# A change to a kernel

A Trainium2 kernel in Tile. Each change is traced through the code before it is run; then its result is given, and at the end why.

## The inputs

From the reference program:

~~~python
D_MODEL = 2048
BATCH = 1
SEQ = 256
DEPTH = 2
DEC_BATCH = 8
DEC_SEQ = 4
PAST_LEN = 2048
PAGE_SIZE = 128
S5_WIDTH = D_MODEL // 2
CONV_WIDTH = D_MODEL - S5_WIDTH
S5_GROUP_CH = 16
S5_GROUPS = S5_WIDTH // S5_GROUP_CH
S5_STATE = 64
IN_COLS = S5_WIDTH + 2 * CONV_WIDTH
CONV_K = 31
D_FF = (11 * D_MODEL) // 4
FFN_K = 3
PE_DIM = 256
LN_EPS = 1e-5
DT_MIN = 1e-3
DT_MAX = 1e-1
ALPHA = (2.0 * DEPTH) ** 0.25
BETA = (8.0 * DEPTH) ** -0.25
kernel_name = "hymba_s5_conformer_convffn_deepnorm_step"
~~~

The reference program's inputs, by name, type and shape:

~~~text
x_prompt: float32 [1, 256, 2048]
x_sample: float32 [8, 4, 2048]
state_s5_re: float32 [2, 8, 64, 64]
state_s5_im: float32 [2, 8, 64, 64]
cache_conv: float32 [2, 8, 30, 1024]
cache_ffn_conv: float32 [2, 8, 2, 11264]
p_prompt: float32 [2, 1, 256, 256]
p_sample: float32 [2, 8, 4, 256]
w_in: float32 [2, 2048, 3072]
s5_lam_re: float32 [2, 64, 64]
s5_lam_im: float32 [2, 64, 64]
s5_log_dt: float32 [2, 64]
s5_b_re: float32 [2, 64, 64, 16]
s5_b_im: float32 [2, 64, 64, 16]
s5_c_re: float32 [2, 64, 16, 64]
s5_c_im: float32 [2, 64, 16, 64]
s5_d: float32 [2, 64, 16]
s5_w_glu: float32 [2, 1024, 1024]
conv_w: float32 [2, 31, 1024]
conv_b: float32 [2, 1024]
conv_ln_g: float32 [2, 1024]
conv_ln_b: float32 [2, 1024]
w_out: float32 [2, 2048, 2048]
ln1_g: float32 [2, 2048]
ln1_b: float32 [2, 2048]
ffn_w_up: float32 [2, 2048, 11264]
ffn_conv_w: float32 [2, 3, 11264]
ffn_conv_b: float32 [2, 11264]
ffn_w_down: float32 [2, 5632, 2048]
ln2_g: float32 [2, 2048]
ln2_b: float32 [2, 2048]
pe_w: float32 [2, 256, 2048]
pe_w_gate: float32 [2, 2048, 2048]
ln3_g: float32 [2, 2048]
ln3_b: float32 [2, 2048]
~~~

## The kernel

This version passes the check below. Parts that the changes do not touch are left out, as marked.

~~~python
from contextlib import ExitStack
import concourse.bass as bass
import concourse.tile as tile
from concourse import mybir
from concourse.masks import make_identity
F32 = mybir.dt.float32
F32R = mybir.dt.float32r
I32 = mybir.dt.int32
AF = mybir.ActivationFunctionType
OP = mybir.AluOpType
P = 128
DM = 2048
KD = DM // P
SEQ = 256
NB = 8
NT = 4
TOK = SEQ + NB * NT
DEPTH = 2
# ... lines 19 to 23 left out
CVC = 8
# ... lines 25 to 30 left out
CW = 30 + SEQ + 1
CS = CK - 1 + NT + 1
CBW = CW + NB * CS
STW = CBW - 3
EW = 2 + SEQ + NB * 6
TG = TOK // 3
STEP = 4
NCH = TOK // STEP
UB = 8
SB = 8
SPLIT_AHEAD = 2
RAW_BUFS = 4
SUB_BUFS = 5
LO_BUFS = 4
RATE = (1.05, 0.9)
SETUP_RATE = 3
BANK = 1400.0
TICK = 2
U_LAG = 8000.0
BACK_LAG = 7000.0
LOAD_LAG = 8000.0
PS_LAG = 1500.0
PJ_LAG = 6000.0
Q_LAG = 3000.0
W1 = 8
MEAN = 4
B_LAG = 6000.0
M0_LAG = 8000.0
# ... lines 59 to 64 stand in the diff
NATIVE = 10
G_CUT = (32, 40, 64, 64)
U_AT = {1: [4], 2: [5], 3: [6], 4: [7]}
PRM = {}
_o = 0
for _n, _w in (("ln1_g", 16), ("ln1_b", 16), ("ln2_g", 16), ("ln2_b", 16),
               ("conv_b", 8), ("conv_ln_g", 8), ("conv_ln_b", 8), ("s5_d", 8),
               ("ffn_conv_w0", 88), ("ffn_conv_w1", 88), ("ffn_conv_w2", 88), ("ffn_conv_b", 88)):
    PRM[_n] = _o
    _o += _w
NPRM = _o
NMIX = PRM["ffn_conv_w0"]
EPARTS = ((0, 1), (2, 3, 4, 5), (6, 7), (8, 9), (10, 11, 12, 13), (14, 15))
def _order(mat, ms, ks, g):
    ms, ks = list(ms), list(ks)
    out = [(mat, k, m) for k in ks for m in ms[:g]]
    for m in ms[g:]:
        out += [(mat, k, m) for k in ks]
    return out
def layer_phases():
    ph = [("u0", _order("w_in", range(4), range(KD), 4))]
    for j in range(CVC):
        ph.append((f"p{j}", _order("w_in", [8 + j, 16 + j], range(KD), 0)))
        if j in U_AT:
            ph.append((f"v{j}", _order("w_in", U_AT[j], range(KD), 0)))
    ph.append(("g", _order("s5_w_glu", range(8), range(8), 4)))
    ph.append(("o", _order("w_out", range(KD), range(KD), 5)))
    for z, ms in enumerate(EPARTS[:3]):
        ph.append((f"e{z}", _order("pe_w", ms, range(PEK), 0)))
    j0 = 0
    for h, n in enumerate(FH):
        ms = [m for j in range(j0, j0 + n) for m in (j, FF + j)]
        ph.append((f"up{h}", _order("ffn_w_up", ms, range(KD), 5 if h == 0 else 0)))
# ... lines 98 to 101 left out
        ph.append((f"dn{h}", dn))
        j0 += n
    for z, ms in enumerate(EPARTS[3:]):
        ph.append((f"e{3 + z}", _order("pe_w", ms, range(PEK), 0)))
    ph.append(("pg", _order("pe_w_gate", range(KD), range(KD), 5)))
    return ph
PHASES = layer_phases()
NBLK = sum(len(b) for _, b in PHASES)
NUNIT = NBLK // UB
assert NUNIT * UB == NBLK
class Meter:
    def __init__(self, core, eng):
        self.core, self.eng = core, eng
    def __getattr__(self, name):
        f = getattr(self.eng, name)
        def call(out, *args, **kw):
# ... lines 118 to 122 left out
            self.core.dve_c = max(self.core.dve_c, self.core.pe_t) + cost
# ... lines 124 to 129 left out
        return self.t[ix[1]]
class Core:
    def __init__(self, tc, a, ctx):
        self.tc, self.nc, self.a, self.ctx = tc, tc.nc, a, ctx
        self.V = Meter(self, tc.nc.vector)
        self.pe_t = self.pe_l = self.dve_t = self.dve_c = 0.0
        self.freed = []
        self.scan = None
        self.rate = SETUP_RATE
        self.bg = []
        self.late, self.timed = [], []
        self.evq, self.ev_pos, self.acc_n = [], 0, 0
        self.lz, self.lz_n = None, 0
        self.pos = 0
        self.next_dma = 0
        self.next_hi = 0
        self.next_lo = 0
        self.raw = {}
# ... lines 148 to 153 stand in the diff
            u = self.next_dma
            t = self.wp.tile([P, UB * P], F32, tag="wraw", name="wraw", bufs=RAW_BUFS)
            self.nc.sync.dma_start(t, self.a["wts"][u])
            self.raw[u] = t
            self.next_dma += 1
    def stream_hi(self, upto):
        upto = min(upto, self.nblk // SB - 1)
        while self.next_hi <= upto:
            s = self.next_hi
            if s < NATIVE:
                self.stream_dma(s)
                self.sub[s] = [self.raw.pop(s)]
                self.next_hi += 1
                self.stream_dma(s + RAW_BUFS - 1)
                continue
            self.stream_dma(s + 1)
            hi = self.wp.tile([P, SB * P], F32R, tag="whi", name="whi", bufs=SUB_BUFS)
            self.nc.scalar.activation(hi, self.raw[s], AF.Copy)
            self.sub[s] = [hi]
            self.next_hi += 1
    def stream_lo(self, upto):
        upto = min(upto, self.nblk // SB - 1)
        while self.next_lo <= upto:
# ... lines 177 to 182 left out
            self.V.tensor_tensor(lo, self.raw.pop(s), self.sub[s][0].bitcast(F32), OP.subtract)
            self.sub[s].append(lo)
            self.next_lo += 1
            self.freed.append((s + RAW_BUFS, self.dve_c + FREE_LAG))
    def next_block(self):
        s, o = divmod(self.pos, SB)
        if o == 0:
# ... lines 190 to 193 left out
            self.sub.pop(s - 1, None)
        if o % TICK == 0:
            if s < NATIVE:
                self.need(2 * s + o // 4)
            self.tick()
        self.pos += 1
        return [w[:, o * P:(o + 1) * P] for w in self.sub[s]]
    def start(self, gen, rate):
        b = [gen, rate, 0.0]
        self.bg.append(b)
        return b
    def defer(self, n, fn):
        self.late.append([n, fn])
    def at(self, ns, fn):
        self.timed.append((self.pe_t + ns, fn))
    def run_timed(self, force=False):
        for x in list(self.timed):
# ... lines 211 to 216 stand in the diff
    def tick(self):
        for x in self.late:
            x[0] -= 1
        while self.late and self.late[0][0] <= 0:
            self.late.pop(0)[1]()
        while self.freed and self.freed[0][1] <= self.pe_t:
            self.stream_dma(self.freed.pop(0)[0])
        self.run_timed()
        if self.scan:
            self.scan[2] = min(self.scan[2] + self.rate * (self.pe_t - self.pe_l), BANK)
            while self.scan and self.scan[2] > 0 and self.step(self.scan):
                pass
        self.pe_l = self.pe_t
        for b in list(self.bg):
            if b is self.scan:
                continue
            b[2] = min(b[2] + b[1], 2 * b[1])
            while b[2] > 0 and self.step(b):
                pass
    def step(self, b):
        t = self.dve_t
        try:
            cost = next(b[0])
        except StopIteration:
            if b in self.bg:
                self.bg.remove(b)
            if b is self.scan:
                self.scan = None
            return False
        if cost is None:
            return False
        b[2] -= self.dve_t - t if b is self.scan else cost
        return True
    def finish(self, b):
        while b in self.bg:
            self.step(b)
            self.run_timed(True)
    def among(self, gens):
        while gens:
# ... lines 256 to 276 left out
    def need(self, k):
        while self.lz is not None and self.lz_n <= k + LOOK:
# ... lines 279 to 283 left out
    def acc_tile(self):
        while self.evq and self.evq[0][0] <= self.acc_n - 5:
            self.evict()
        self.acc_n += 1
        return self.ps.tile([P, 512], F32, tag="acc", name="acc", bufs=5)
    def evict(self):
        self.evq.pop(0)[1]()
# ... lines 291 to 296 left out
    def run(self, blocks, xs, evac, sums=None, wide=False):
# ... lines 298 to 300 left out
        for _, k, m in blocks:
# ... lines 302 to 306 left out
            if m not in accs:
                if wide and len(accs) == 4:
                    accs[m] = (1 << 30, self.ps.tile([P, 512], F32, tag="one", name="acc5", bufs=1))
                else:
                    t = self.acc_tile()
                    accs[m] = (self.acc_n, t)
            out = accs[m][1][:, :TOK]
            n = seen[m]
            first, last = n == 0, n == tot[m] - 1
            if len(w) == 1:
                self.pe_t += 485.0
                nc.tensor.matmul(out, w[0], self.x32[k], start=first, stop=last)
            else:
                xh, xl = xs(k)
                self.pe_t += 400.0
                nc.tensor.matmul(out, w[0], xh, start=first, stop=False)
                if k == k0 and not last and (pend or not seen[m]):
                    nc.tensor.matmul(out, w[1], xh, start=False, stop=False)
                    pend.append((out, w[0], xl))
                else:
                    nc.tensor.matmul(out, w[0], xl, start=False, stop=False)
                    nc.tensor.matmul(out, w[1], xh, start=False, stop=last)
            seen[m] += 1
            if last:
                a, t = accs.pop(m)
# ... lines 332 to 337 stand in the diff
        for b in range(4):
            c = slice(32 * b, 32 * b + 32)
            self.nc.tensor.matmul(out[c], w[:, c], x, start=start, stop=stop, tile_position=(0, 32 * b))
    def ln_begin(self, n):
        return {"n": n, "i": 0}
    def ln_tile(self, tag, bufs=1):
        return self.lp.tile([P, TOK], F32, tag=tag, name=tag, bufs=bufs)
    def ln_banks(self, st, n):
        if st["n"] != DM:
            return [self.acc_tile() for _ in range(n)]
        t = self.ps.tile([P, 2, 512], F32, tag="two", name="lnp", bufs=1)
        return [t[:, i] for i in range(n)]
    def ln_acc(self, st, v, last=False):
        nc = self.nc
        i = st["i"]
        st["i"] += 1
        if i == 0:
            def mean():
                cps = self.ln_banks(st, 1)[0]
                nc.tensor.matmul(cps[:, :TOK], self.ones_d, v, start=True, stop=True)
                st["c"], st["s1"], st["s2"] = self.ln_tile("ln_c"), self.ln_tile("ln_s1"), self.ln_tile("ln_s2")
                nc.scalar.activation(st["c"], cps[:, :TOK], AF.Copy, scale=float(DM) / P)
                st["v0"] = v
            def first():
                self.V.tensor_tensor(v, v, st["c"], OP.subtract)
                nc.scalar.activation(st["s2"], v, AF.Square)
            self.defer(st.get("mean", 2) if st["n"] == DM else MEAN, mean)
            self.defer(2, first)
            return
        def shift():
            if not (last and st.get("pre")):
                self.V.tensor_tensor(v, v, st["c"], OP.subtract)
            st["q"] = self.ln_tile("ln_q", 1)
            nc.scalar.activation(st["q"], v, AF.Square)
        def add():
            if last:
                st["tail"] = (v, st["q"])
                return
            self.V.tensor_tensor(st["s1"], st["v0"] if i == 1 else st["s1"], v, OP.add)
            self.V.tensor_tensor(st["s2"], st["s2"], st["q"], OP.add)
        self.defer(1, shift)
        self.defer(2, add)
    def ln_pre(self, st, v, scale=1.0):
# ... lines 381 to 384 left out
    def ln_finish(self, st, fill=None, keep=False, subs=()):
# ... lines 386 to 393 left out
        st["md"], st["r"] = b1[:, :TOK], b0[:, 8:8 + TOK]
# ... lines 395 to 400 left out
        nc.tensor.matmul(b1[:, :TOK], full, st["s1"], start=True, stop=False)
        fill(0)
        stats(1, 0, tail[0])
        nc.tensor.matmul(b1[:, :TOK], full, tail[0], start=False, stop=True)
# ... lines 405 to 409 left out
        def sub(n=1):
            while subs and n:
                subs.pop(0)()
# ... lines 413 to 446 left out
        nc.tensor.matmul(b0[:, 8:8 + TOK], self.ones_d[:TG], dg.rearrange("p z t -> p (z t)"),
# ... lines 448 to 474 left out
    def prm(self, name, i):
        if name in ("ln3_g", "ln3_b"):
            return self.ln3[:, self.layer, int(name == "ln3_b"), i:i + 1]
        o = PRM[name] + i
        if o >= NMIX:
            return self.parf[:, o - NMIX:o - NMIX + 1]
        return self.par[:, o:o + 1]
    def ln_layer(self, st, which, fill=None):
        nc = self.nc
        early = 2 if which == 3 else 2
        self.ln_finish(st, fill, subs=[lambda m=m: self.ln_sub(st, self.x32[m]) for m in range(early)])
        gb = [(self.prm(f"ln{which}_g", m), self.prm(f"ln{which}_b", m)) for m in range(KD)]
        def norm(m):
            t = self.ln_scale(st, self.x32[m])
            g, b = gb[m]
            nc.scalar.activation(self.xh[m], t, AF.Identity, bias=b, scale=g)
            nc.scalar.activation(self.x32[m], t, AF.Identity, bias=b, scale=g)
# ... lines 492 to 497 left out
    def setup(self, mp):
        nc, a = self.nc, self.a
        C = DEPTH * NPAIR
        V = self.V
        room = [(self.stack_tile(mp).rearrange("p s w -> p (s w)"), 4 * STW // C)]
        room += [(self.sm[n].rearrange("p q i m -> p (q i m)"), k) for n, k in (("e", 16), ("o", 13))]
        used = [0]
        def tl(w=C):
            k = -(-w // C)
            while used[0] + k > room[0][1]:
                room.pop(0)
# ... lines 509 to 511 left out
            return room[0][0][:, o:o + w]
# ... lines 513 to 516 left out
        def exp_parts(x, y, n, r, acc, si):
# ... lines 518 to 522 left out
            V.tensor_scalar(acc, r, 1.0 / 40320.0, None, op0=OP.mult)
            for f in (5040.0, 720.0, 120.0, 24.0, 6.0, 2.0, 1.0):
                V.scalar_tensor_tensor(acc, acc, 1.0 / f, r, op0=OP.add, op1=OP.mult)
            V.tensor_scalar(si.bitcast(I32), n, 127.0, 8388608.0, op0=OP.add, op1=OP.mult)
            return acc, si
# ... lines 528 to 618 left out
        self.pe_t += 1700.0
# ... lines 620 to 624 left out
    def wait(self, ns):
        t = self.pe_t + ns
        for _ in range(40):
            if self.pe_t >= t:
                return
            yield None
    def until(self, t):
        yield from self.wait(t - self.pe_t)
    def big_tile(self):
        return self.pp.tile([P, 4 * STW], F32R, tag="big", name="big", bufs=1)
    def stack_tile(self, mp, j=0):
        if j % 2:
            return self.big_tile().bitcast(F32).rearrange("p (s w) -> p s w", s=4)
        return mp.tile([P, 4, STW], F32, tag="stack", name="stack", bufs=1)
# ... lines 639 to 665 left out
    def s5_out(self, l, c, cc, bc, pw, bs, work):
# ... lines 667 to 670 left out
        cb = cc.rearrange("p q i o -> p q (i o)").rearrange("p q (k w) -> p q k w", k=1).to_broadcast(shp)
        ap = [self.aP[:, i, :, sl].rearrange("p k q -> p q k").rearrange("p q (k o) -> p q k o", o=1)
              .to_broadcast(shp) for i in range(2)]
        V.tensor_tensor(m1, cb, ap[0], OP.mult)
        V.tensor_tensor(m2, cb, ap[1], OP.mult)
        yield 1.0
        V.tensor_tensor(pw[:, :, 0, 1:5], m1[:, :, :, :CIN], m2[:, :, :, CIN:], OP.subtract)
        V.scalar_tensor_tensor(pw[:, :, 1, 1:5], m1[:, :, :, CIN:], -1.0, m2[:, :, :, :CIN],
                               op0=OP.mult, op1=OP.subtract)
        nc.scalar.activation(pw[:, :, 0, 0], cc[:, :, 0], AF.Copy)
        nc.scalar.activation(pw[:, :, 1, 0], cc[:, :, 1], AF.Copy, scale=-1.0)
        yield 1.0
        shp = [P, 4, 2 * CIN]
        s1, s2 = work(shp), work(shp)
        bb = bc.rearrange("p q i o -> p q (i o)")
        qq = [self.q[:, i, sl].rearrange("p (q o) -> p q o", o=1).to_broadcast(shp) for i in range(2)]
        V.tensor_tensor(s1, bb, qq[0], OP.mult)
        V.tensor_tensor(s2, bb, qq[1], OP.mult)
        for g in range(2):
            h = slice(g * ST, (g + 1) * ST)
            V.tensor_tensor(bs[h, :, 0, g], s1[h, :, :CIN], s2[h, :, CIN:], OP.subtract)
            V.tensor_tensor(bs[h, :, 1, g], s1[h, :, CIN:], s2[h, :, :CIN], OP.add)
        yield 1.0
    def s5_steps(self, bs, pw, kp):
# ... lines 695 to 700 stand in the diff
                                 pw[:, q, i, 0:4].rearrange("p k o -> p (k o)"), start=(i == 0), stop=(i == 1),
                                 tile_position=(0, 32 * q))
        kv = kps[:, :4 * CIN].rearrange("p (k o) -> p k o", o=CIN)
        for g in range(2):
            nc.scalar.activation(kp[:, 3:7, g], kv, AF.Copy, scale=self.mask2[:, g:g + 1])
    def s5_early(self, l, pool):
        nc, V, eng = self.nc, self.V, self.nc.sync
        def once(n, shp):
            return pool.tile(shp, F32, name=n, tag=n, bufs=1)
        pw, bs, kp = once("pw", [P, 4, 2, 5, CIN]), once("bsm", [P, 4, 2, 2, CIN]), once("kp", [P, 7, 2, CIN])
        sd = once("s5de", [P, S5C])
        o = PRM["s5_d"]
        eng.dma_start(sd, self.a["prm"][l][:, o:o + S5C])
        nc.gpsimd.memset(bs, 0.0)
        nc.gpsimd.memset(kp[:, 0:3], 0.0)
        def work(shp):
            n = 1
# ... lines 718 to 746 left out
    def s5(self, l, mp):
# ... lines 748 to 768 left out
        def work(shp):
            while finals:
                finals.pop(0)()
# ... lines 772 to 809 left out
        def load_u(c):
            us = mp.tile([P, 4, NCH], F32, name="ust", tag="ust", bufs=2)
            d = self.u_d[c][0].rearrange("(q c) s n -> c q s n", q=4)
            for s in range(4):
                nc.sync.dma_start(us[32 * s:32 * s + 32], d[:, :, s])
            return us
        def make_e(c, bt, qb=None):
            m = bt
            if not early:
                m = work([P, 4, 2, ST])
                yield from self.s5_into(m, bt, qb)
            mf = m.rearrange("p q i s -> p (q i) s")
            ef = em.rearrange("p q i m -> p (q i) m")
            for g in range(2):
                nc.scalar.activation(ef[:, :, g * ST:(g + 1) * ST], mf, AF.Copy, scale=self.mask2[:, g:g + 1])
        def make_o(c, cc, bc=None):
            if early:
                pk = cc
# ... lines 828 to 834 stand in the diff
                self.at(PS_LAG + 500.0, lambda: state.update(k=False))
                yield None
                k0 = kp[:, 3].rearrange("p g o -> p (g o)")
                V.scalar_tensor_tensor(k0, self.eye, self.prm("s5_d", c), k0, op0=OP.mult, op1=OP.add)
                kd = self.dp.tile([P, 7 * 2 * CIN], F32, tag="k_d", name="k_d", bufs=2)
                G.dma_start(kd, kp.rearrange("p k g o -> p (k g o)"))
                pk = pw[:, :, :, 1:5]
            while state["p"] < c - 1:
                yield None
            of = om.rearrange("p q i (r g o) -> p (q i) r g o", g=2, o=CIN)
            pf = pk.rearrange("p q i k o -> p (q i) k o")
            for g in range(2):
                h = slice(g * ST, (g + 1) * ST)
                nc.scalar.activation(of[h, :, :, g], pf[h], AF.Copy)
            if early:
                self.at(PS_LAG, lambda: state.update(o=c))
                return
            def back():
                load_t(c, kd)
                self.at(LOAD_LAG, lambda: state.update(o=c))
            self.at(BACK_LAG, back)
        def tables(c):
            tb = mp.tile([P, 2, N4], I32, tag="stb", name="stb", bufs=1)
            shp = [P, 4, NCH]
            f = self.fint[:, cols(c)].rearrange("p (q o) -> p q o", o=1).to_broadcast(shp)
            n = self.tix.rearrange("p (o n) -> p o n", o=1).to_broadcast(shp)
            tv = tb.rearrange("p k (q n) -> p k q n", n=NCH)
            G.tensor_tensor(tv[:, 1], n, f, OP.mult)
            G.tensor_tensor(tb[:, 0], tb[:, 1], self.quart.to_broadcast([P, N4]), OP.add)
            m = self.mag[:, cols(c)].rearrange("p (q o) -> p q o", o=1).to_broadcast(shp)
            k = self.keep.rearrange("p (o n) -> p o n", o=1).to_broadcast(shp)
            for i in range(2):
                G.tensor_tensor(d0[:, i], k, m, OP.mult)
            f = tb.bitcast(F32)
            self.at(2500.0, lambda: nc.scalar.activation(f, tb, AF.Sin, scale=6.283185307179586 / 4294967296.0))
            return f
# ... lines 871 to 876 stand in the diff
            return v
        def scan(c, v, tb):
            shp = [P, 2, N4]
            cosb, sinb = [tb[:, k:k + 1].to_broadcast(shp) for k in range(2)]
            A, B = work(shp), work(shp)
            V.tensor_tensor(A, v[:, :, :N4], cosb, OP.mult)
            V.tensor_tensor(B, v[:, :, :N4], sinb, OP.mult)
            yield 1.0
            V.tensor_tensor(A[:, 0], A[:, 0], B[:, 1], OP.add)
            V.tensor_tensor(A[:, 1], A[:, 1], B[:, 0], OP.subtract)
            yield 1.0
            Af = A.rearrange("p r t -> p (r t)")
            V.tensor_tensor_scan(Af, d0.rearrange("p r q n -> p (r q n)"), Af, 0.0, OP.mult, OP.add)
            yield 1.0
            V.tensor_tensor(B, A, cosb, OP.mult)
            yield 1.0
            V.tensor_tensor(A, A, sinb, OP.mult)
            yield 1.0
            Av, Bv = [t.rearrange("p r (q n) -> p r q n", n=NCH) for t in (A, B)]
            e = SEQ // STEP
            while state["p"] < c - 1:
                yield None
            for i in range(2):
                G.tensor_copy(H[:, i, :, e:], h0[:, 4 * c:4 * c + 4, i])
            V.tensor_tensor(H[:, 0, :, 1:e], Bv[:, 0, :, 0:e - 1], Av[:, 1, :, 0:e - 1], OP.subtract)
            V.tensor_tensor(H[:, 1, :, 1:e], Av[:, 0, :, 0:e - 1], Bv[:, 1, :, 0:e - 1], OP.add)
            yield 1.0
            def final():
                f = fin[:, 4 * c:4 * c + 4]
                G.tensor_tensor(f[:, :, 0, 0:1], Bv[:, 0, :, e - 1:e], Av[:, 1, :, e - 1:e], OP.subtract)
                G.tensor_tensor(f[:, :, 1, 0:1], Av[:, 0, :, e - 1:e], Bv[:, 1, :, e - 1:e], OP.add)
                for i in range(2):
                    G.tensor_tensor(f[:, :, i, 1:], f[:, :, i, 1:], Bv[:, i, :, e:], OP.add)
            finals.append(final)
# ... lines 911 to 916 stand in the diff
                self.strips(o, om[:, q, 0], H[:, 0, q], False, False)
                self.strips(o, om[:, q, 1], H[:, 1, q], False, True)
            return y
        def gelu(c, y):
            y5 = mp.tile([P, N4], F32, tag="y5", name="y5", bufs=1)
            w = mp.tile([P, N4], F32, tag="yw", name="yw", bufs=1)
            nc.scalar.activation(w, y[:, :N4], AF.Square)
            nc.scalar.activation(y5, y[:, :N4], AF.Copy)
            self.at(PS_LAG + 1000.0, lambda: state.update(y=False))
            nc.scalar.activation(w, w, AF.Identity, bias=1.0, scale=0.044715)
            yield from self.wait(1500.0)
            V.tensor_tensor(w, w, y5, OP.mult)
            nc.scalar.activation(w, w, AF.Tanh, scale=0.7978845608028654)
            yield from self.wait(1000.0)
            V.scalar_tensor_tensor(w, w, 1.0, y5, op0=OP.add, op1=OP.mult)
            d = self.dp.tile([P, 4, NCH], F32, tag="y_d", name="y_d", bufs=2)
            G.dma_start(d, w.rearrange("p (q n) -> p q n", n=NCH))
            dv = d.rearrange("(r c) q n -> c r q n", r=4)
            u = self.u32[c].rearrange("p (r n) -> p r n", r=4)
            def back():
                for q in range(4):
                    nc.sync.dma_start(u[32 * q:32 * q + 32], dv[:, :, q])
                self.gdone.append((c, self.pe_t + LOAD_LAG))
# ... lines 940 to 942 left out
        state = {"i": -1, "p": -1, "e": -1, "o": -1, "y": False, "k": False}
        finals = []
        def prep():
            if l == 0:
                yield from self.wait(Q_LAG)
            while l and not self.u_d:
# ... lines 949 to 952 left out
            for c in range(S5C):
                while state["i"] < c - 1:
                    yield None
                yield from make_e(c, *ge)
                state["e"] = c
                if c + 1 < S5C:
                    self.at(B_LAG, lambda: nxt.append(load_e(c + 1, nc.sync)))
                yield from make_o(c, *go)
                if c + 1 < S5C:
                    go = load_o(c + 1, nc.sync)
                    while not nxt:
                        yield None
                    ge = nxt.pop()
                    yield from self.wait(3000.0)
            self.rate = RATE[l]
        def main():
            if l == 0:
                yield from self.wait(M0_LAG)
            G.memset(om, 0.0)
# ... lines 972 to 978 stand in the diff
                state["i"] = c
                yield from self.wait(PS_LAG)
                yield from scan(c, v, tb)
                if c + 1 < S5C:
                    tb = tables(c + 1)
                streams.insert(0, tail(c, us.pop(c)))
        def loads():
            for c in range(S5C):
                while c not in self.u_d or state["p"] < c - 2:
                    yield None
                yield from self.until(self.u_d[c][1])
                us[c] = load_u(c)
                self.at(LOAD_LAG, lambda c=c: ready.add(c))
        def tail(c, us):
# ... lines 993 to 999 stand in the diff
            state["p"] = c
            yield from self.wait(PS_LAG)
            yield from gelu(c, y)
        nxt = []
        go0 = load_o(0, nc.gpsimd)
        bt0 = None if early else self.s5_load(l, 0, mp, nc.gpsimd, "b")
        if l:
            G.tensor_copy(kp[:, 0, 0, 0:1], self.x32[0][:, 0:1])
        G.memset(bs, 0.0)
        G.memset(kp[:, 0:3], 0.0)
        G.memset(H[:, :, :, 0:1], 0.0)
        if l == 0:
            self.rate = SETUP_RATE
            yield from self.setup(mp)
        us, ready = {}, set()
        streams = [loads(), prep(), main()]
        yield from self.among(streams)
        nc.gpsimd.dma_start(a["fin"][l], fin)
    def mixer(self, l, ph):
        nc, a = self.nc, self.a
        V = self.V
        with self.tc.tile_pool(name="mx", bufs=1) as mp:
            self.u32 = [mp.tile([P, TOK], F32, name=f"u32_{c}", tag=f"u32_{c}") for c in range(S5C)]
            cvo = [mp.tile([P, TOK], F32, name=f"cvo_{c}", tag=f"cvo_{c}") for c in range(CVC)]
            self.u_d, self.gdone = {}, []
            scan = self.scan = self.start(self.s5(l, mp), 0.0)
            def ev_u(m, acc):
                t = self.u32[m].rearrange("p (s n) -> p s n", s=STEP)
                nc.scalar.activation(t, acc.rearrange("p (n s) -> p s n", s=STEP), AF.Copy)
                d = self.dp.tile([P, STEP, NCH], F32, tag=f"u_d{m}", name=f"u_d{m}", bufs=1)
                nc.gpsimd.dma_start(d, t)
                self.u_d[m] = (d, self.pe_t + U_LAG)
            self.run(ph["u0"], self.xs, ev_u)
            cst = self.ln_begin(CVC * P)
            stacks, cbuf, cws = {}, {}, {}
            def taps(j):
                cws[j] = mp.tile([P, 4, 8, 32], F32, tag="cw", name="cw", bufs=1)
                nc.gpsimd.dma_start(cws[j], a["convw"][l, j])
            def stack(j):
                cb, d = cbuf.pop(j)
                out = self.stack_tile(mp, j)
                def back(eng):
                    for s in range(4):
                        eng.dma_start(out[32 * s:32 * s + 32], d[:, s:s + STW].rearrange("(b c) w -> c b w", b=4))
                back(nc.gpsimd if j < CVC - 1 else nc.sync)
                nc.gpsimd.dma_start(a["convo"][l, j], d)
                stacks[j] = out
            def window(t, b, off):
                w = t[:, b, off:off + (NB - 1) * CS + NT]
                return bass.AP(tensor=w.tensor, offset=w.offset, ap=[list(w.ap[0]), [CS, NB], [1, NT]])
            gsplit = set()
            def split_g(force=False, n=S5C):
                while n and self.gdone and (force or self.gdone[0][1] <= self.pe_t):
                    c = self.gdone.pop(0)[0]
# ... lines 1054 to 1082 stand in the diff
                        part["v"] = t
                        return
                    nc.scalar.activation(t, acc, AF.Tanh, scale=0.5)
                    v = part["v"]
                    def glu():
                        V.scalar_tensor_tensor(cb[:, 30:30 + SEQ], t[:, :SEQ], 1.0, v[:, :SEQ],
                                               op0=OP.add, op1=OP.mult)
                        new = cb[:, CW:].rearrange("p (b t) -> p b t", t=CS)[:, :, CK - 1:CK - 1 + NT]
                        V.scalar_tensor_tensor(new, t[:, SEQ:].rearrange("p (b t) -> p b t", t=NT), 1.0,
                                               v[:, SEQ:].rearrange("p (b t) -> p b t", t=NT),
                                               op0=OP.add, op1=OP.mult)
                        nc.gpsimd.dma_start(d, cb)
# ... lines 1095 to 1107 stand in the diff
                split_g()
                while k not in gsplit:
                    self.step(scan)
                    self.run_timed(True)
                    split_g(True)
                return self.xh[8 + k], self.xl[8 + k]
            def ev_g(m, acc):
                t = mp.tile([P, TOK], F32, tag="cvt", name="gt", bufs=3)
                nc.scalar.activation(t, acc, AF.Tanh, scale=0.25)
                w = mp.tile([P, TOK], F32, tag="cvt", name="gt", bufs=3)
                V.scalar_tensor_tensor(w.rearrange("p (n s) -> p s n", s=STEP),
                                       t.rearrange("p (s n) -> p s n", s=STEP), 1.0,
                                       self.u32[m].rearrange("p (s n) -> p s n", s=STEP), op0=OP.add, op1=OP.mult)
# ... lines 1121 to 1131 stand in the diff
            self.flush()
            self.ln_finish(cst, lambda z: z and fill(z), keep=True)
            th = {}
            def c_norm(j):
                t = self.ln_scale(cst, cvo[j])
                nc.scalar.activation(cvo[j], t, AF.Identity, bias=self.prm("conv_ln_b", j),
                                     scale=self.prm("conv_ln_g", j))
                nc.scalar.activation(t, cvo[j], AF.Tanh, scale=0.5)
                th[j] = t
            def c_silu(j):
                V.scalar_tensor_tensor(cvo[j], th.pop(j), 1.0, cvo[j], op0=OP.add, op1=OP.mult)
                self.split_hi(8 + j, cvo[j], 0.5)
            self.lazy(self.pipeline(CVC, ((0, lambda j: self.ln_sub(cst, cvo[j])), (1, c_norm), (2, c_silu),
                                          (3, lambda j: self.split_lo(8 + j, cvo[j], 0.5)))))
            if G_CUT[2] < G_CUT[3]:
                fill(2)
            self.load_p(l, mp)
            st = self.ln_begin(DM)
# ... lines 1150 to 1152 left out
            def ev_o(m, acc):
                V.scalar_tensor_tensor(self.x32[m], self.x32[m], 1.0 if m == KD - 1 else ALPHA, acc,
                                       op0=OP.mult, op1=OP.add)
                self.ln_acc(st, self.x32[m], m == KD - 1)
# ... lines 1157 to 1160 left out
    def load_p(self, l, mp):
        nc = self.nc
        t = self.big_tile()
        self.phi, self.plo = [t[:, i * PEK * TOK:(i + 1) * PEK * TOK].rearrange("p (k t) -> p k t", k=PEK)
                              for i in range(2)]
        p32 = mp.tile([P, PEK, TOK], F32, name="p32", tag="sw", bufs=4)
# ... lines 1167 to 1169 left out
    def embed_part(self, ph, z, e):
        self.run(ph[f"e{z}"], lambda k: (self.phi[:, k], self.plo[:, k]),
                 lambda m, acc: self.nc.scalar.activation(e[m % 8], acc, AF.Copy, scale=0.5))
    def ffn(self, l, ph, st, e8):
        nc, a = self.nc, self.a
        V = self.V
        with self.tc.tile_pool(name="ff", bufs=1) as fp:
            self.parf = fp.tile([P, NPRM - NMIX], F32, name="parf", tag="parf")
            nc.sync.dma_start(self.parf, a["prm"][l][:, NMIX:])
# ... lines 1179 to 1183 left out
            hh = [fp.tile([P, TOK], F32R, name=f"hh{i}", tag=f"hh{i}") for i in range(nh)]
            hl = [fp.tile([P, TOK], F32R, name=f"hl{i}", tag=f"hl{i}") for i in range(nh)]
# ... lines 1186 to 1189 left out
            def ev_up(m, acc):
# ... lines 1191 to 1194 left out
                es = e[:, 2 + SEQ:].rearrange("p (b x) -> p b x", x=6)
                nc.gpsimd.tensor_copy(es[:, :, 0:2], cache[:, z])
                nc.scalar.activation(e[:, 2:2 + SEQ], acc[:, :SEQ], AF.Copy)
                nc.scalar.activation(es[:, :, 2:6], acc[:, SEQ:].rearrange("p (b t) -> p b t", t=NT), AF.Copy)
                o = fp.tile([P, EW], F32, tag="fo", name="fo", bufs=3)
                w = EW - 2
                nc.scalar.activation(o[:, :w], e[:, 2:EW], AF.Identity,
                                     bias=self.prm("ffn_conv_b", m), scale=self.prm("ffn_conv_w2", m))
                V.scalar_tensor_tensor(o[:, :w], e[:, 1:EW - 1], self.prm("ffn_conv_w1", m), o[:, :w],
                                       op0=OP.mult, op1=OP.add)
                V.scalar_tensor_tensor(o[:, :w], e[:, 0:EW - 2], self.prm("ffn_conv_w0", m), o[:, :w],
                                       op0=OP.mult, op1=OP.add)
                nc.gpsimd.tensor_copy(stage[:, z, :, 0], e[:, SEQ:EW:6])
                nc.gpsimd.tensor_copy(stage[:, z, :, 1], e[:, SEQ + 1:EW:6])
# ... lines 1209 to 1211 left out
                g = half.pop(j)
# ... lines 1213 to 1215 left out
                h = th[:, :TOK]
                V.tensor_tensor(h[:, :SEQ], g[:, :SEQ], o[:, :SEQ], OP.mult)
                V.tensor_tensor(h[:, SEQ:].rearrange("p (b t) -> p b t", t=NT),
# ... lines 1219 to 1224 left out
            def ev_d0(m, acc):
                V.scalar_tensor_tensor(self.x32[m], self.x32[m], ALPHA, acc, op0=OP.mult, op1=OP.add)
            def ev_dn(m, acc):
                V.tensor_tensor(self.x32[m], self.x32[m], acc, OP.add)
                if last:
                    self.ln_acc(st, self.x32[m], m == KD - 1)
# ... lines 1231 to 1247 left out
    def samp4(self, t):
        w = t[:, SEQ + 2:SEQ + 2 + (NB - 1) * 6 + NT]
        return bass.AP(tensor=w.tensor, offset=w.offset, ap=[list(w.ap[0]), [6, NB], [1, NT]])
    def embed(self, l, ph, st, e8):
        nc, a = self.nc, self.a
        V = self.V
        with self.tc.tile_pool(name="pg", bufs=1) as ep:
            e = e8 + [ep.tile([P, TOK], F32, name=f"e{m}", tag=f"e{m}") for m in range(8, KD)]
# ... lines 1256 to 1258 left out
            def ev(m, acc):
                t = ep.tile([P, TOK], F32, tag="et", name="et", bufs=2)
                nc.scalar.activation(t, acc, AF.Tanh, scale=0.5)
                V.scalar_tensor_tensor(t, t, 1.0, e[m], op0=OP.add, op1=OP.mult)
                V.scalar_tensor_tensor(self.x32[m], self.x32[m], 1.0 if m == KD - 1 else ALPHA, t,
                                       op0=OP.mult, op1=OP.add)
                self.ln_acc(st3, self.x32[m], m == KD - 1)
                if m == 6:
                    self.ln_pre(st3, self.x32[KD - 1], ALPHA)
            self.run(ph["pg"], self.xs, ev, wide=True)
# ... lines 1269 to 1273 left out
        def out(m):
            t = self.ln_scale(st3, self.x32[m])
            nc.scalar.activation(self.x32[m], t, AF.Identity, bias=self.prm("ln3_b", m), scale=self.prm("ln3_g", m))
# ... lines 1277 to 1279 left out
    def build(self):
# ... lines 1281 to 1288 left out
        self.x32 = [pp.tile([P, TOK], F32, name=f"x32_{k}") for k in range(KD)]
        self.xh = [pp.tile([P, TOK], F32R, name=f"xh_{k}") for k in range(KD)]
        self.xl = [pp.tile([P, TOK], F32R, name=f"xl_{k}") for k in range(KD)]
# ... lines 1292 to 1306 left out
        e = SEQ // STEP
# ... lines 1308 to 1320 left out
        C = DEPTH * NPAIR
# ... lines 1322 to 1327 left out
        for l in range(DEPTH):
            self.layer = l
            self.par = pp.tile([P, NMIX], F32, name="par", tag="par", bufs=1)
            nc.sync.dma_start(self.par, a["prm"][l][:, :NMIX])
            st = self.mixer(l, ph)
            with tc.tile_pool(name="e8", bufs=1) as ep:
                e8 = [ep.tile([P, TOK], F32, name=f"e{m}", tag=f"e{m}") for m in range(8)]
# ... lines 1335 to 1340 left out
def _pack(inp):
# ... lines 1342 to 1355 left out
    def feat(xp, xs):
        x = np.concatenate([xp.reshape(SEQ, -1), xs.reshape(NB * NT, -1)], 0)
        return np.ascontiguousarray(x.T)
    o["xt"] = feat(f["x_prompt"], f["x_sample"]).reshape(KD, P, TOK)
    o["pt"] = np.stack([feat(f["p_prompt"][l], f["p_sample"][l]).reshape(PEK, P, TOK).transpose(1, 0, 2)
                        for l in range(DEPTH)])
    prm = np.zeros((DEPTH, P, NPRM), np.float32)
    for l in range(DEPTH):
        def put(name, v):
            v = v.reshape(-1, P).T
            prm[l, :, PRM[name]:PRM[name] + v.shape[1]] = v
        for n in ("ln1_g", "ln1_b", "ln2_g", "ln2_b", "conv_b", "conv_ln_g", "conv_ln_b",
# ... lines 1368 to 1371 left out
    o["prm"] = prm
    o["ln3"] = np.stack([f[n].reshape(DEPTH, KD, P) for n in ("ln3_g", "ln3_b")], 1).transpose(3, 0, 1, 2)
# ... lines 1374 to 1376 left out
    o["s5par"] = np.stack([st(f["s5_lam_re"]), st(f["s5_lam_im"]), st(ld)], 1)
    b = np.stack([f[n].reshape(DEPTH, S5C, 4, 2, ST, CIN) for n in ("s5_b_re", "s5_b_im")], 4)
    b = b.transpose(0, 1, 3, 6, 2, 4, 5).reshape(DEPTH, S5C, 1, 32, 4, 2, ST)
    o["s5b"] = np.broadcast_to(b, (DEPTH, S5C, 4, 32, 4, 2, ST)).reshape(DEPTH, S5C, P, 4, 2, ST)
    def by_state(names, order):
        v = np.stack([f[n].transpose(order).reshape(DEPTH, NPAIR, 2, ST, CIN) for n in names], 2)
# ... lines 1383 to 1385 left out
    o["h0"] = np.stack([f[n].reshape(DEPTH, NB, NPAIR, 2, ST).transpose(0, 3, 4, 2, 1).reshape(DEPTH, P, NPAIR, NB)
                        for n in ("state_s5_re", "state_s5_im")], 3)
    cw = np.zeros((DEPTH, CVC, 4, 32, 4, 8, 32), np.float32)
    w = np.zeros((DEPTH, 32, CVC * P), np.float32)
    w[:, :CK] = f["conv_w"]
    w = w.reshape(DEPTH, 8, 4, CVC, 4, 32).transpose(0, 3, 2, 5, 4, 1)
    for i in range(32):
        cw[:, :, :, i, :, :, i] = w[:, :, :, i]
    o["convw"] = cw.reshape(DEPTH, CVC, P, 4, 8, 32)
    cv = np.zeros((DEPTH, CVC, P, CBW), np.float32)
    cc = f["cache_conv"].reshape(DEPTH, NB, CK - 1, CVC, P).transpose(0, 3, 4, 1, 2)
    for b in range(NB):
        cv[..., CW + b * CS:CW + b * CS + CK - 1] = cc[:, :, :, b]
# ... lines 1399 to 1405 left out
OUTS = {
    "y": (KD, P, TOK),
    "fin": (DEPTH, P, NPAIR, 2, 9),
    "convo": (DEPTH, CVC, P, CBW),
    "ffno": (DEPTH, P, FF, 2, 9, 2),
}
def _unpack(r):
    import numpy as np
    y = r["y"].reshape(DM, TOK)
    yp = np.ascontiguousarray(y[:, :SEQ].T).reshape(1, SEQ, DM)
    ys = np.ascontiguousarray(y[:, SEQ:].T).reshape(NB, NT, DM)
# ... lines 1417 to 1419 left out
    cp = np.ascontiguousarray(co[..., SEQ:SEQ + CK - 1].transpose(0, 3, 1, 2)).reshape(DEPTH, 1, CK - 1, CVC * P)
    cs = co[..., CW:].reshape(DEPTH, CVC, P, NB, CS)[..., NT:NT + CK - 1]
    cs = np.ascontiguousarray(cs.transpose(0, 3, 4, 1, 2)).reshape(DEPTH, NB, CK - 1, CVC * P)
# ... lines 1423 to 1440 left out
~~~

## The check

Each version is built for the chip and then run in the instruction-level simulator with its race detector on. The run must end, and the outputs must be finite and agree with the reference within bounds. A version can fail by a data race, a semaphore race, a deadlock, NaN or inf, wrong values, a read of memory that it has not written, or a refusal by the build. The simulator fills memory that was never written with NaN and refuses most reads of bytes that still belong to an earlier tile. Tile gives a tile its slot at its first write; tiles of one tag take their slots in the order in which the code first writes them, while other ready work may be reordered; a deadlock over slots is found when the kernel is built.

## Change 1, to the kernel above

~~~diff
--- before.py
+++ after.py
@@ -59,6 +59,8 @@
 L0_LAG = 4000.0
 LOOK = 1
 FREE_LAG = 500.0
+ISSUE_SPAN = 6000.0
+ISSUE_MAX = 330
 EARLY_LAG = 7000.0
 EARLY_RATE = 0.5
 EV_GAP = 10
@@ -148,6 +150,7 @@
         self.sub = {}
         self.nblk = DEPTH * NBLK
         self.early = {}
+        self.side, self.issued = [], []
     def stream_dma(self, upto):
         upto = min(upto, self.nblk // UB - 1)
         while self.next_dma <= upto:
@@ -211,6 +214,11 @@
             if force or x[0] <= self.pe_t:
                 self.timed.remove(x)
                 x[1]()
+    def room(self, n):
+        self.issued = [x for x in self.issued if x[0] > self.pe_t - ISSUE_SPAN]
+        return sum(x[1] for x in self.issued) + n <= ISSUE_MAX
+    def spent(self, n):
+        self.issued.append((self.pe_t, n))
     def flush(self):
         while self.late:
             self.late.pop(0)[1]()
@@ -332,6 +340,8 @@
                 self.evq.append((a, lambda m=m, t=t: evac(m, t[:, :TOK])))
             if self.evq and self.pos - self.ev_pos >= EV_GAP:
                 self.evict()
+            if self.side:
+                self.side.pop(0)()
         while self.evq:
             self.evict()
     def strips(self, out, w, x, start, stop):
@@ -695,6 +705,7 @@
         nc = self.nc
         kps = self.ps.tile([P, 512], F32, tag="one", name="kps", bufs=1)
         self.pe_t += 400.0
+        self.spent(64)
         for i in range(2):
             for q in range(4):
                 nc.tensor.matmul(kps[32 * q:32 * q + 32, :4 * CIN], bs[:, q, i].rearrange("p g c -> p (g c)"),
@@ -828,7 +839,7 @@
             else:
                 yield from self.s5_out(l, c, cc, bc, pw, bs, work)
                 yield from self.wait(PJ_LAG)
-                while state["y"]:
+                while state["y"] or not self.room(64):
                     yield None
                 state["k"] = True
                 self.s5_steps(bs, pw, kp)
@@ -871,6 +882,7 @@
         def inject(us):
             v = self.ps.tile([P, 2, 512], F32, tag="two", name="bu", bufs=1)
             self.pe_t += 1000.0
+            self.spent(128)
             for q in range(4):
                 for i in range(2):
                     self.strips(v[:, i, q * NCH:(q + 1) * NCH], em[:, q, i], us[:, q], True, True)
@@ -911,6 +923,7 @@
         def project(c, us):
             y = self.ps.tile([P, 512], F32, tag="one", name="y", bufs=1)
             self.pe_t += 1500.0
+            self.spent(192)
             for q in range(4):
                 o = y[:, q * NCH:(q + 1) * NCH]
                 self.strips(o, tms[c % 2][:, q], us[:, q], True, False)
@@ -972,7 +985,7 @@
             tb = tables(0)
             initial()
             for c in range(S5C):
-                while c not in ready or state["e"] < c:
+                while c not in ready or state["e"] < c or not self.room(128):
                     yield None
                 self.rate = RATE[l]
                 v = inject(us[c])
@@ -993,7 +1006,7 @@
             yield from self.wait(PJ_LAG)
             while finals:
                 finals.pop(0)()
-            while state["o"] < c or state["k"]:
+            while state["o"] < c or state["k"] or not self.room(192):
                 yield None
             state["y"] = True
             y = project(c, us)
@@ -1054,29 +1067,41 @@
                     self.split_x(8 + c, self.u32[c])
                     gsplit.add(c)
                     n -= 1
-            def conv(j):
-                st, cw = stacks.pop(j), cws.pop(j)
-                o = self.acc_tile()
-                for k in range(8):
-                    self.tick()
+            def conv(j, behind=None):
+                st, cw, o = stacks.pop(j), cws.pop(j), []
+                def step(k):
+                    if not k:
+                        o.append(self.acc_tile())
                     self.pe_t += 500.0
+                    self.spent(32)
                     if j == CVC - 3 and k >= 4:
                         split_g(n=1)
                     for b in range(4):
-                        nc.tensor.matmul(o[32 * b:32 * b + 32, :SEQ], cw[:, b, k], st[:, b, 4 * k:4 * k + SEQ],
+                        nc.tensor.matmul(o[0][32 * b:32 * b + 32, :SEQ], cw[:, b, k], st[:, b, 4 * k:4 * k + SEQ],
                                          start=(k == 0), stop=False, tile_position=(0, 32 * b))
                     for b in range(4):
-                        nc.tensor.matmul(o[32 * b:32 * b + 32, SEQ:TOK], cw[:, b, k], window(st, b, CW + 4 * k),
+                        nc.tensor.matmul(o[0][32 * b:32 * b + 32, SEQ:TOK], cw[:, b, k],
+                                         window(st, b, CW + 4 * k),
                                          start=False, stop=(k == 7), tile_position=(0, 32 * b))
-                nc.scalar.activation(cvo[j], o[:, :TOK], AF.Identity, bias=self.prm("conv_b", j))
-                self.ln_acc(cst, cvo[j], j == CVC - 1)
+                    if k == 7:
+                        nc.scalar.activation(cvo[j], o[0][:, :TOK], AF.Identity, bias=self.prm("conv_b", j))
+                        self.ln_acc(cst, cvo[j], j == CVC - 1)
+                        if behind:
+                            behind()
+                return [lambda k=k: step(k) for k in range(8)]
+            def conv_now(j):
+                while self.side:
+                    self.side.pop(0)()
+                for f in conv(j):
+                    self.tick()
+                    f()
             for j in range(CVC):
                 cb = mp.tile([P, CBW], F32, tag="cbuf", name="cbuf", bufs=1)
                 nc.gpsimd.dma_start(cb, a["convi"][l, j])
                 d = self.dp.tile([P, CBW], F32, tag="cb_d", name="cb_d", bufs=2)
                 cbuf[j] = (cb, d)
                 part = {}
-                def ev(m, acc):
+                def ev(m, acc, cb=cb, d=d, part=part):
                     t = mp.tile([P, TOK], F32, tag="cvt", name="cvt", bufs=3)
                     if m < 16:
                         nc.scalar.activation(t, acc, AF.Copy, scale=0.5)
@@ -1095,13 +1120,18 @@
                         part["done"] = True
                     self.defer(2, glu)
                 self.run(ph[f"p{j}"], self.xs, ev)
+                def behind(j=j, part=part):
+                    if j:
+                        taps(j - 1)
+                    while "done" not in part:
+                        self.late.pop(0)[1]()
+                    stack(j)
+                while self.side:
+                    self.side.pop(0)()
                 if j > 1:
-                    conv(j - 2)
-                if j:
-                    taps(j - 1)
-                while "done" not in part:
-                    self.late.pop(0)[1]()
-                stack(j)
+                    self.side = conv(j - 2, behind)
+                else:
+                    behind()
                 if j in U_AT:
                     self.run(ph[f"v{j}"], self.xs, ev_u)
             def xs_g(k):
@@ -1121,11 +1151,11 @@
                 self.split_x(m, w, 0.25)
             sums = self.sums(ph["g"])
             self.run(ph["g"][:G_CUT[0] - 12], xs_g, ev_g, sums)
-            conv(CVC - 2)
+            conv_now(CVC - 2)
             taps(CVC - 1)
             self.run(ph["g"][G_CUT[0] - 12:G_CUT[0]], xs_g, ev_g, sums)
             self.finish(scan)
-            conv(CVC - 1)
+            conv_now(CVC - 1)
             def fill(z):
                 self.run(ph["g"][G_CUT[z]:G_CUT[z + 1]], xs_g, ev_g, sums)
             fill(0)
~~~

### Trace

1. Hunks in order.
   - New constants `ISSUE_SPAN`, `ISSUE_MAX`.
   - New lists `side` and `issued`, and new `room` and `spent`.
   - `run` pops one `side` step per block.
   - `s5_steps`, `inject` and `project` record 64, 128 and 192. Their callers in `make_o`, `main` and `tail` also wait on `room(...)`.
   - `conv` becomes eight step closures on one `acc` bank, reading tags `stack`/`big` and `cw`. `conv_now` drains them.
   - `ev` binds `cb`, `d` and `part`.
   - `behind` holds `taps(j - 1)`, the wait for `done`, and `stack(j)`.
   - Two calls in the gate phase become `conv_now`.

2. Closures. `glu` is deferred and can now run after the loop has rebound `cb`, `d` and `part`. `def ev(m, acc, cb=cb, d=d, part=part)` fixes them per iteration, and `run` calls `evac(m, t[:, :TOK])` with two arguments. `behind(j=j, part=part)` is bound too. `step(k)` uses the `j` of its own `conv` call. The bindings agree.

3. Trips of the loop.
   - j=0: `behind()` at once gives `stack(0)`.
   - j=1: `taps(0)`, `stack(1)`, then v1.
   - j=2: `conv(0)` pops stack 0 and cw 0. v2 has 16 blocks, so eight steps fit. Step 7 then calls `taps(1)` and `stack(2)`.
   - j=5: there is no v phase, so `conv(3)` runs in p6, and `taps(4)`, `stack(5)` follow at its step 7.
   - j=7: `conv(5)` runs in the first 20 blocks of "g", then `taps(6)`, `stack(7)`.
   - `conv_now(6)` finds stack 6 (made in p7) and cw 6.
   - `taps(7)` precedes `conv_now(7)`.

   Every pop finds its key.

4. Slots of `cw`, `stack` and `big`. Can a new tile be written before the old one's last read? `taps(j-1)` and `stack(j)` come after `if k == 7`, behind the last matmuls of `conv(j-2)`, which had cw j-2 and the stack of the same parity. The order of first writes and last reads is unchanged.

5. Tag `cbuf`, one slot. At j=6 the load of cb6 is written in code while `glu` of j=5 may still be deferred, since `run` ends by evicting and `defer(2, glu)` needs two ticks. Is that a slot cycle? cb5's release needs `glu` 5 and its DMA to `d`. Those need `t`, `v` and cb5, all written already, and nothing of cb6. The cb6 load waits for the slot while the other ready work goes ahead. There is no cycle.

6. Tag `cb_d`, `bufs=2`. d6 is first written in `glu` 6, after p6. d4 was last read in `stack(4)`, which ran at the end of `conv(2)` in v4. d5 is read at step 7 inside p6. There is space for d6.

7. `acc`, five banks. In p and v one run accumulator is open at a time, and each lasts 16 blocks. A conv bank lasts 8, so it is closed before five more allocations. In "g", `_order(..., 4)` opens four. The order is g0, conv5, g1, g2, g3, making five live. `conv_now(6)` asks for a sixth while g0 to g3 are open. conv5 was closed by its activation at step 7 (block 8), so one bank is free. Slots come from a free pool rather than a fixed ring, so conv6 takes conv5's. Before conv7, the run to block 32 has closed g0 to g3. It fits.

8. PSUM flags. Conv step 0 uses `start=(k == 0)` on four 32-partition strips for `:SEQ`, and then `start=False` for `SEQ:TOK`. The Trainium skill's PSUM page says a first matmul clears the bits of the whole bank in its quadrant, so the second range finds clear bits and overwrites. Interleaved run matmuls target other banks, since two live tiles do not share one. Accumulation survives the interleaving.

9. `split_g` inside `conv(5)`. It overwrites `xh[8 + c]`. p7's reads are already in program order before "g". `xs_g` returns only after `k` is in `gsplit`, and `gdone` is popped once. A split between two g blocks touches a chunk not yet used by `xs_g`. This closes.

10. LN order. `ln_acc` runs for j = 0..7 in order. `mean` stays ahead of `first` in `late`, which pops only from its head. `behind` pops only if `done` is missing, and at step 7 (about four ticks in) `glu` has run. `st["c"]` exists before `shift` of j=1, which comes a full phase later.

11. The `room` gate. The forced loops are `while k not in gsplit: self.step(scan); self.run_timed(True)` and `finish`. `pe_t` does not move in them except by scan's own matmuls. `wait` escapes after 40 tries, but `room` has no such escape. Could a projection still be pending there?
    - `conv_now(6)` records 8 × 32 = 256 over 4000 ns. `room(192)` needs at most 138 in the last 6000 ns.
    - At `xs_g(5)`, block 20, all 256 are in the window, so a pending project(5) would spin for ever.
    - At `xs_g(7)`, block 28, about 3200 ns later, five or six steps (160 to 192) remain, so project(7) would spin too.

    The hazard is real if the scan is late.

12. Is it late? u0, p and v are 64 + 256 + 64 = 384 blocks at 400 to 485, about 160 µs, plus six convs of 4 µs. The scan has eight chunks. `prep` waits 6000 + 3000 per chunk plus its vector work, near 15 µs, so about 120 to 130 µs after the first load and the set-up. In p and v the side steps record 256 over 7200 ns per phase and then leave the rest of the phase free, so the gate delays a chunk by a few µs only. The margin is narrow, and the costs in `Meter` and the body of `among` are left out. The printed lines do not show a pending projection at block 20 or later.

13. New operands. The matmuls, tiles and engines are the same as before, so no legality or space question arises. Side steps lose their own `self.tick()`, but the blocks of the run tick.

14. Weighing. Data order, slots and banks close. The riskiest new access is the cb6 load traced before `glu` 5, closed by the slot's release depending on all uses of cb5. The open risk is the endless `room` loop in `xs_g`, possible but not shown. The forecast is a pass, with a hang as the main alternative.

Verdict before the run: it passes the check (chance of passing: 62 in 100).

### Result

The version deadlocked.

~~~text
DeadlockException: Deadlock detected!
Tile cbuf_2836 (needed by I-2837, InstDMACopy from kernel.py::1100) is waiting for a slot of tag 'cbuf' (without tag= or offset=, a tile's tag is its name) of pool 'mx' (bufs=1); all of that tag's slots are held by cbuf_2601.
If the tiles on a line above must be live at the same time, raise bufs= for their tag or give some of them another tag.
  line 1467, in kernel: with tile.TileContext(nc) as tc:
~~~

## Trying a fix

The message says that the load into `cbuf_2836`, `dma_start(cb, a["convi"][l, j])`, needs the one `cbuf` slot while `cbuf_2601` holds it. Before the change, `while "done" not in part` ran before the loop went round, so `glu` preceded the next load. The change moved it into `behind`. With no v phase at j=5, 6 and 7, `run` ends by evicting, `glu` stays deferred, and the load of cb6 or cb7 is traced before `glu` of the previous trip. Likely 2601 and 2836 are cb5 and cb6. Step 5 assumed that later work overtakes the load, but `dma_start(d, cb)` goes on the same gpsimd queue as the waiting load, which likely closes the cycle. A repair must trace `glu` before the next load; a second buffer would cost space. The end of the trip covers every j.

~~~diff
--- before.py
+++ after.py
@@ -1135,4 +1135,6 @@
                 if j in U_AT:
                     self.run(ph[f"v{j}"], self.xs, ev_u)
+                while "done" not in part:
+                    self.late.pop(0)[1]()
             def xs_g(k):
                 split_g()
~~~

Each cb is now fully used in code before the next load, as in the passing kernel, while the convs stay spread over the blocks. `late` is popped in order, and holds `glu` whenever `done` is missing. Tracing had reached the exit of the TileContext, so the `room` loops ended there; the forced pop hardly moves `pe_t`. The remaining risk is a second slot cycle in `acc`: g0 to g3 and one conv fill five banks. Chance of passing: 79 in 100.

The patched version passed the check.

The run confirms that emitting `glu` before the next load ends the deadlock, and the feared `acc` cycle did not appear. It does not separate the order of uses from the shared gpsimd queue, which the try calls only likely. The patch cures the fault, though the patched version was not run on a chip. It gives up the two-tick delay of `glu` at j=5 and 6, and at j=7, where no next `cbuf` load needs it.

## Why change 1 failed

The deciding point is the one-slot tag: the order is safe when every use of the slot's holder stands in the code before the first write of the next tile. Otherwise the load waits for a release that depends on accesses emitted after it, and the build deadlocks if one of those accesses cannot pass the load. Before the change the drain `while "done" not in part` ran in each trip, ahead of the next `cb`. For j=2..4 the ticks of a `v` phase still gave that order after the change. `U_AT` has no 5, so the turn from j=5 to j=6 lost it. The DMA of `glu` on the load's own Pool queue is the likely link that closes the cycle.

On a chip. The build stops while the instructions are being ordered, so no program exists and nothing reaches a chip.

The trace in hindsight. Step 5 went wrong. It picked out cb6's load ahead of `glu` 5, then closed with "the other ready work goes ahead". That assumed work emitted later could pass a load stuck on a one-slot tag. It did not note that the DMA to `d` and the load are both `nc.gpsimd.dma_start`. Asking what the moved drain had protected would have shown the inversion. Step 14 repeated the false closure.

Step 11 named a second risk, the `room` loop. The patched version keeps `ISSUE_MAX = 330`, and by that step's counts `room(192)` would refuse a projection at `xs_g(5)` (256 + 192 = 448) and at `xs_g(7)` (at least 160 + 192 = 352). The run ended, so no projection hung there. The failing version got past these loops too: they are Python loops that run while the instructions are emitted, and its message comes from the `with tile.TileContext(nc) as tc:` line, where they are scheduled on leaving the block.

To carry over. When a change defers a drain past a loop turn, check for each tag that every use of the tile whose slot is to be reused is still emitted before the next tile's first write: with `bufs=1`, the previous tile. Take first the turns with no phase in between. Where the kernel fixes that engine's issue order, as `tc.manual_schedule` does, issuing both on one queue makes such an inversion especially suspect.
